# A change to a kernel

A Trainium2 kernel in Tile. Each change is traced through the code before it is run; then its result is given, and at the end why.

## The inputs

From the reference program:

~~~python
D_MODEL = 1024
BATCH = 1
SEQ = 1024
DEPTH = 1
CHUNK = 64
N_META = 16
Q_BLOCK = 128
D_MIX = D_MODEL
FOX_HEADS = 8
FOX_HEAD_DIM = 64
FOX_WIDTH = FOX_HEADS * FOX_HEAD_DIM
HG_HEADS = 4
HG_EXPAND = 128
HG_HEAD_V = (D_MIX - FOX_WIDTH) // HG_HEADS
HG_K = HG_HEADS * HG_EXPAND
HG_V = HG_HEADS * HG_HEAD_V
D_FF = -(-8 * D_MODEL // (3 * 256)) * 256
EPS = 1e-6
MASK_VALUE = -1e30
LOG_F_MIN = -30.0
IN_SIZES = (FOX_WIDTH, FOX_WIDTH, FOX_WIDTH, FOX_HEADS, HG_K, HG_K, HG_V, HG_V)
IN_COLS = sum(IN_SIZES)
kernel_name = "hymba_fox_hgrn2_hybrid_trunk"
_drawn_inputs = setup_inputs
def setup_inputs(seed: int = 0) -> dict:
    key = jax.random.key(seed)
    ks = jax.random.split(key, 14)
    nrm = lambda k, shape, s: jax.random.normal(k, shape, jnp.float32) * s
    return {
        "x": nrm(ks[0], (BATCH, SEQ, D_MODEL), 1.0),
        "meta": nrm(ks[1], (N_META, D_MODEL), 1.0),
        "norm_mix_w": 1.0 + nrm(ks[2], (DEPTH, D_MODEL), 0.02),
        "w_in": nrm(ks[3], (DEPTH, D_MODEL, IN_COLS), D_MODEL ** -0.5),
        "fox_f_bias": 2.0 + nrm(ks[4], (DEPTH, FOX_HEADS), 0.5),
        "hgrn_lb_raw": nrm(ks[5], (DEPTH, HG_K), 1.0),
        "hgrn_norm_w": 1.0 + nrm(ks[6], (DEPTH, HG_HEAD_V), 0.02),
        "w_out": nrm(ks[7], (DEPTH, D_MIX, D_MODEL), D_MIX ** -0.5),
        "norm_ffn_w": 1.0 + nrm(ks[8], (DEPTH, D_MODEL), 0.02),
        "w_ffn_gate": nrm(ks[9], (DEPTH, D_MODEL, D_FF), D_MODEL ** -0.5),
        "w_ffn_up": nrm(ks[10], (DEPTH, D_MODEL, D_FF), D_MODEL ** -0.5),
        "w_ffn_down": nrm(ks[11], (DEPTH, D_FF, D_MODEL), D_FF ** -0.5),
        "norm_final_w": 1.0 + nrm(ks[12], (D_MODEL,), 0.02),
    }
def setup_inputs(seed=0):
    import zlib
    import numpy as np
    out = dict(_drawn_inputs(seed))
    spreads = {}
    factors = {'meta': 3.198,
     'norm_mix_w': 3.728,
     'hgrn_norm_w': 6.38,
     'norm_ffn_w': 12.284,
     'norm_final_w': 8.34}
    for name, (base, spread) in spreads.items():
        noise = np.random.default_rng([zlib.crc32(name.encode()), seed]).standard_normal(out[name].shape)
        drawn = base * np.exp(spread * noise) if base else spread * noise
        out[name] = __import__('jax').numpy.asarray(drawn.astype(out[name].dtype))
    for name, factor in factors.items():
        out[name] = (out[name] * factor).astype(out[name].dtype)
    return out
~~~

## The kernel

This version passes the check below.

~~~python
from contextlib import ExitStack
import concourse.bass as bass
import concourse.tile as tile
from concourse import mybir
from concourse._compat import with_exitstack
from concourse.masks import make_identity
F32 = mybir.dt.float32
F32R = mybir.dt.float32r
I32 = mybir.dt.int32
AF = mybir.ActivationFunctionType
ALU = mybir.AluOpType
AX = mybir.AxisListType
PSUM = bass.MemoryType.PSUM
DRAM = bass.MemoryType.DRAM
P = 128
D = 1024
KT = D // P
META = 16
SEQ = 1024
L = META + SEQ
NT = SEQ // P
HEADS = 8
HD = 64
HGH = 4
DFF = 2816
FT = DFF // P
EPS = 1e-6
BIG = 1e30
ECLAMP = 2.0 ** 60
HF_MIN = -41.0
PRIO = 4000
LOG_F_MIN = -30.0
C_FQ, C_FK, C_FV, C_FF, C_HQ, C_HF, C_HI, C_HG = 0, 512, 1024, 1536, 1544, 2056, 2568, 3080
def f32(ap):
    return ap.bitcast(F32)
@with_exitstack
def hybrid_trunk(
    ctx: ExitStack,
    tc: tile.TileContext,
    x: bass.AP,
    meta: bass.AP,
    norm_mix_w: bass.AP,
    w_in: bass.AP,
    fox_f_bias: bass.AP,
    hgrn_lb_raw: bass.AP,
    hgrn_norm_w: bass.AP,
    w_out: bass.AP,
    norm_ffn_w: bass.AP,
    w_ffn_gate: bass.AP,
    w_ffn_up: bass.AP,
    w_ffn_down: bass.AP,
    norm_final_w: bass.AP,
    out: bass.AP,
):
    nc = tc.nc
    vec, act, pool, pe, sync = nc.vector, nc.scalar, nc.gpsimd, nc.tensor, nc.sync
    act.preload_act_table_set("natural_log_exp_and_others")
    dram = ctx.enter_context(tc.tile_pool(name="dram", bufs=1, space=DRAM))
    v_dram = dram.tile([NT + 1, P, HEADS, P], F32, name="v_dram")
    hv_dram = dram.tile([NT + 1, P, HGH * P], F32, name="hv_dram")
    nl_dram = dram.tile([HEADS, L], F32, name="nl_dram")
    mix_dram = dram.tile([KT, P, SEQ], F32, name="mix_dram")
    hT_dram = dram.tile([FT, P, SEQ], F32, name="hT_dram")
    h_dram = dram.tile([NT, P, D], F32, name="h_dram")
    left = lambda name, bufs=1: tc.tile_pool(name=name, bufs=bufs, side="left")
    right = lambda name, bufs=1: tc.tile_pool(name=name, bufs=bufs, side="right")
    const = ctx.enter_context(left("const"))
    ident = const.tile([P, P], F32, name="ident")
    make_identity(nc, ident)
    def keep(t, pattern, base, cm):
        pool.affine_select(out=t, in_=t, pattern=pattern, compare_op=ALU.is_ge, fill=0.0, base=base, channel_multiplier=cm)
    mbase = const.tile([P, P], F32, name="mbase")
    pool.memset(mbase, 1.0)
    mb3 = mbase.rearrange("p (a b) -> p a b", b=4)
    keep(mb3, [[4, 32], [1, 4]], 0, -1)
    keep(mb3, [[-4, 32], [0, 4]], 0, 1)
    mlev = {}
    for lev in (4, 8, 16):
        m = const.tile([P, 256], F32, name=f"mlev{lev}")
        pool.memset(m, 1.0)
        m4 = m.rearrange("p (c a b) -> p c a b", c=4, b=lev)
        keep(m4, [[0, 4], [-2 * lev, 64 // lev], [0, lev]], 0, 1)
        keep(m4, [[0, 4], [2 * lev, 64 // lev], [0, lev]], lev - 1, -1)
        mlev[lev] = m.bitcast(I32).rearrange("p (a b) -> p a b", b=lev)
    zero = const.tile([P, P], F32, name="zero")
    pool.memset(zero, 0.0)
    reset4 = const.tile([P, 512], F32, name="reset4")
    pool.memset(reset4, 1.0)
    pool.memset(reset4.rearrange("p (a b) -> p a b", b=4)[:, :, 0:1], 0.0)
    fbias = const.tile([P, HEADS], F32, name="fbias")
    sync.dma_start(out=fbias, in_=fox_f_bias[0, :].partition_broadcast(P))
    lbraw = const.tile([P, HGH], F32, name="lbraw")
    sync.dma_start(out=lbraw, in_=hgrn_lb_raw[0, :].rearrange("(h p) -> p h", p=P))
    hnw = const.tile([P, 1], F32, name="hnw")
    sync.dma_start(out=hnw, in_=hgrn_norm_w[0, :].rearrange("(p o) -> p o", o=1))
    lbe = const.tile([P, HGH], F32, name="lbe")
    vec.tensor_sub(lbe, lbraw, lbraw)
    act.activation(lbe, lbe, AF.Exp)
    lbs = const.tile([P, HGH], F32, name="lbs")
    vec.reciprocal(lbs, lbe)
    vec.tensor_mul(lbs, lbs, lbe)
    lb = const.tile([P, HGH], F32, name="lb")
    vec.tensor_sub(lb, lbs, lbs)
    omlb = const.tile([P, HGH], F32, name="omlb")
    vec.tensor_scalar(omlb, lb, -1.0, 1.0, ALU.mult, ALU.add)
    lnomlb = const.tile([P, HGH], F32, name="lnomlb")
    act.activation(lnomlb, omlb, AF.Ln)
    small = ctx.enter_context(left("small", 4))
    def rstd(ss, n, rows, width):
        v = small.tile([P, 8], F32, name="rs_v", tag="rs_v")[:rows, :width]
        y = small.tile([P, 8], F32, name="rs_y", tag="rs_y")[:rows, :width]
        t = small.tile([P, 8], F32, name="rs_t", tag="rs_t")[:rows, :width]
        vec.tensor_scalar(v, ss, 1.0 / n, EPS, ALU.mult, ALU.add)
        act.activation(y, v, AF.Ln)
        act.activation(y, y, AF.Exp, scale=-0.5)
        vec.tensor_mul(t, y, y)
        vec.tensor_mul(t, t, v)
        vec.tensor_scalar(t, t, -0.5, 1.5, ALU.mult, ALU.add)
        vec.tensor_mul(y, y, t)
        return y
    w1 = ctx.enter_context(left("w1", 2))
    uT_pool = left("uT")
    uT = uT_pool.__enter__()
    u = (uT.tile([P, KT, L], F32R, name="u_hi"), uT.tile([P, KT, L], F32R, name="u_lo"))
    ps_pool = tc.tile_pool(name="ps", bufs=2, space=PSUM)
    ps = ps_pool.__enter__()
    def bank(tag, bufs=None):
        return ps.tile([P, 512], F32, name=tag, tag=tag, **({"bufs": bufs} if bufs else {}))
    dense = lambda: bank("dense", 3)
    def split(hi, lo, src, hi_engine=None):
        if hi_engine is pool:
            pool.tensor_scalar(hi, src, 1.0, 0.0, ALU.mult, ALU.add)
        else:
            act.copy(hi, src)
        vec.tensor_sub(lo, src, f32(hi))
    def norm_transpose(u, xt, rows, wb, xn_pool, col):
        xn = xn_pool.tile([P, D], F32, name="xn", tag="xn")
        junk = xn
        ss = small.tile([P, 1], F32, name="ss", tag="ss")
        act.activation(junk[:rows], xt[:rows], AF.Square, accum_out=ss[:rows])
        r = rstd(ss[:rows], D, rows, 1)
        vec.scalar_tensor_tensor(xn[:rows], xt[:rows], r, wb[:rows], ALU.mult, ALU.mult)
        for g in range(2):
            pt = bank("tr")
            p3 = pt.rearrange("p (k t) -> p k t", t=P)
            for k in range(4):
                pe.transpose(p3[:, k, :rows], xn[:rows, (4 * g + k) * P:(4 * g + k + 1) * P], ident[:rows, :rows])
            hi = u[0][:, 4 * g:4 * g + 4, col:col + rows]
            act.copy(hi, p3[:, :, :rows])
            vec.tensor_sub(u[1][:, 4 * g:4 * g + 4, col:col + rows], p3[:, :, :rows], f32(hi))
    def load_m(c0, wsrc):
        st = w1.tile([P, KT, P], F32, name="w_st", tag="w_st")
        sync.dma_start(out=st, in_=wsrc.rearrange("(k p) c -> p k c", p=P)[:, :, c0:c0 + P])
        hi = w1.tile([P, KT, P], F32R, name="w_hi", tag="w_hi")
        lo = w1.tile([P, KT, P], F32R, name="w_lo", tag="w_lo")
        split(hi, lo, st)
        return hi, lo
    def after(ins, other):
        tc.add_manual_dep(ins.ins, other.ins.name,
                          mybir.DependencyInfo(mybir.DependencyClass.NoSync, mybir.DependencyReason.DATA), reason="order")
    def mm3(o, ah, al, bh, bl, first=True, last=True, skip=False):
        pe.matmul(o, lhsT=ah, rhs=bh, start=first, stop=False, skip_group_check=skip)
        pe.matmul(o, lhsT=ah, rhs=bl, start=False, stop=False, skip_group_check=skip)
        pe.matmul(o, lhsT=al, rhs=bh, start=False, stop=last, skip_group_check=skip)
    def form1(u, w, c0, n):
        o = dense()
        hi, lo = w
        for k in range(KT):
            mm3(o[:, :n], hi[:, k, :], lo[:, k, :], u[0][:, k, c0:c0 + n], u[1][:, k, c0:c0 + n], k == 0, k == KT - 1)
        return o[:, :n]
    FULL = ((0, 348), (348, 346), (694, 346))
    REAL = ((META, 512), (META + 512, 512))
    def load_w2(pool_, c0, n, name):
        res = []
        for j in range(4):
            st = w1.tile([P, 2, n], F32, name="w_st", tag="w_st")
            sync.dma_start(out=st, in_=w_in[0, j * 256:(j + 1) * 256, c0:c0 + n].rearrange("(k p) c -> p k c", p=P))
            hi = pool_.tile([P, 2, n], F32R, name=f"{name}h{j}", bufs=1)
            lo = pool_.tile([P, 2, n], F32R, name=f"{name}l{j}", bufs=1)
            split(hi, lo, st)
            res.append((hi, lo))
        return res
    def form2(w, col, c0, n):
        o = dense()
        for k in range(KT):
            wh, wl = w[k // 2]
            mm3(o[:, :n], u[0][:, k, col:col + P], u[1][:, k, col:col + P],
                wh[:, k % 2, c0:c0 + n], wl[:, k % 2, c0:c0 + n], k == 0, k == KT - 1)
        return o
    TILES = [(0, P, META), (NT, META, 0)] + [(t, P, META + t * P) for t in range(1, NT)]
    with right("w2h") as w2h, right("norm", 2) as npool:
        wb = npool.tile([P, D], F32, name="wb", bufs=1)
        whi = None
        for slot, rows, col in TILES:
            xt = npool.tile([P, D], F32, name="xt", tag="xt", bufs=3)
            sync.dma_start(out=xt[:rows], in_=meta if slot == NT else x[0, slot * P:(slot + 1) * P, :])
            if whi is None:
                sync.dma_start(out=wb, in_=norm_mix_w[0, :].partition_broadcast(P))
                whi = load_w2(w2h, C_HI, 512, "whi")
            norm_transpose(u, xt, rows, wb, npool, col)
            o = form2(whi, col, 0, 512)
            hvt = npool.tile([P, HGH * P], F32, name="hvt", tag="hvt")
            act.copy(hvt[:rows], o[:rows])
            sync.dma_start(out=hv_dram[slot, :rows], in_=hvt[:rows])
    fv_pool = left("fv", 2)
    fv = fv_pool.__enter__()
    hg_pool = right("hg", 2)
    hg = hg_pool.__enter__()
    def fox_v(wv, z, tiles):
        for slot, rows, col in tiles:
            oa = form2(wv, col, 0, 256)
            ob = form2(wv, col, 256, 264)
            vt = fv.tile([P, HEADS, P], F32R, name="vt", tag="vt")
            for g, o in ((0, oa), (1, ob)):
                src = o[:rows, 0:256].rearrange("p (h d) -> p h d", d=HD)
                act.copy(vt[:rows, 4 * g:4 * g + 4, 0:HD], src)
                vec.tensor_sub(vt[:rows, 4 * g:4 * g + 4, HD:P], src, f32(vt[:rows, 4 * g:4 * g + 4, 0:HD]))
            sync.dma_start(out=v_dram[slot, :rows], in_=f32(vt[:rows]))
            vec.tensor_add(z[:rows, slot, :], ob[:rows, 256:264], fbias[:rows])
    def fox_gates(z):
        az = fv.tile([P, NT + 1, HEADS], F32, name="az", bufs=1)
        act.activation(az, z, AF.Abs)
        act.activation(az, az, AF.Exp, scale=-1.0)
        act.activation(az, az, AF.Ln, bias=1.0)
        vec.tensor_scalar(z, z, 0.0, None, ALU.min)
        vec.tensor_sub(z, z, az)
        nlT = fv.tile([HEADS, L], F32, name="nlT", tag="vt")
        for (dst, slots) in ((0, (NT,)), (META, (0, 1, 2, 3)), (META + 512, (4, 5, 6, 7))):
            pt = bank("tr")
            rows = META if slots[0] == NT else P
            for j, s in enumerate(slots):
                pe.transpose(pt[:HEADS, j * P:j * P + rows], z[:rows, s, :], ident[:rows, :rows])
            act.copy(nlT[:, dst:dst + rows * len(slots)], pt[:HEADS, :rows * len(slots)])
        resetg = fv.tile([HEADS, L], F32, name="resetg", tag="vt")
        pool.memset(resetg, 1.0)
        for g in range(1, 4):
            pool.memset(resetg[:, META + 256 * g:META + 256 * g + 1], 0.0)
        vec.tensor_tensor_scan(nlT, resetg, nlT, 0.0, ALU.mult, ALU.add)
        sync.dma_start(out=nl_dram, in_=nlT)
    def hgrn_proj(h):
        g = hg.tile([P, L], F32, name="hg_g", tag="hg_g")
        nk = hg.tile([P, L], F32, name="hg_n", tag="hg_n")
        w = load_m(C_HF + h * P, w_in[0])
        for c0, n in FULL:
            o = form1(u, w, c0, n)
            xs = hg.tile([P, 512], F32, name="gx", tag="gx", bufs=1)[:, :n]
            e = hg.tile([P, 512], F32, name="ge", tag="ge")[:, :n]
            l = hg.tile([P, 512], F32, name="gs", tag="gs")[:, :n]
            gc = g[:, c0:c0 + n]
            vec.tensor_scalar(xs, o, HF_MIN, None, ALU.max)
            act.activation(e, xs, AF.Exp, scale=-1.0)
            act.activation(l, e, AF.Ln, bias=1.0)
            act.activation(gc, e, AF.Ln, bias=1.0, scale=lb[:, h:h + 1])
            vec.tensor_sub(gc, gc, l)
            vec.tensor_scalar(gc, gc, LOG_F_MIN, None, ALU.max)
            vec.scalar_tensor_tensor(nk[:, c0:c0 + n], xs, lnomlb[:, h:h + 1], l, ALU.subtract, ALU.add)
        qs, sgs = [], []
        for (c, sc, tag, lst) in ((C_HQ, float(P) ** -0.5, "hg_q", qs), (C_HG, 1.0, "hg_s", sgs)):
            w = load_m(c + h * P, w_in[0])
            for c0, n in REAL:
                o = form1(u, w, c0, n)
                e = hg.tile([P, 512], F32, name="ge", tag="ge")
                s = hg.tile([P, 512], F32, name="gs", tag="gs")
                act.activation(e, o, AF.Exp, scale=-1.0)
                pool.tensor_scalar(e, e, ECLAMP, 0.0, ALU.min, ALU.max)
                act.activation(s, e, AF.Ln, bias=1.0)
                act.activation(s, s, AF.Exp, scale=-1.0)
                q = hg.tile([P, 512], F32, name=tag, tag=tag)
                vec.scalar_tensor_tensor(q, o, sc, s, ALU.mult, ALU.mult)
                lst.append(q)
        return g, nk, qs, sgs
    def hgrn_compute(h, g, nk, qs, sgs):
        hv = hg.tile([P, NT + 1, P], F32, name="hv", tag="hv", bufs=1)
        sync.dma_start(out=hv[:, :NT, :], in_=hv_dram[:NT, :, h * P:(h + 1) * P].rearrange("t p c -> p t c"))
        sync.dma_start(out=hv[:META, NT, :], in_=hv_dram[NT, :META, h * P:(h + 1) * P])
        pm = hg.tile([P, META], F32, name="pm", tag="pm")
        vec.tensor_tensor_scan(pm, reset4[:, 1:2].to_broadcast([P, META]), g[:, :META], 0.0, ALU.mult, ALU.add)
        kdm = hg.tile([P, META], F32, name="kdm", tag="kdm")
        vec.tensor_add(kdm, pm, nk[:, :META])
        act.activation(kdm, kdm, AF.Exp, scale=-1.0, bias=pm[:, META - 1:META])
        pt = bank("tr")
        pe.transpose(pt[:META, :P], kdm, ident)
        kdmT = hg.tile([META, P], F32, name="kdmT", tag="kdmT", bufs=1)
        act.copy(kdmT, pt[:META, :P])
        pt = bank("tr")
        pe.matmul(pt[:, :P], lhsT=kdmT, rhs=hv[:META, NT, :], start=True, stop=True)
        S = hg.tile([P, P], F32, name="S", tag="S", bufs=3)
        act.copy(S, pt[:, :P])
        for un in range(2):
            col = META + 512 * un
            gu, nu, q = g[:, col:col + 512], nk[:, col:col + 512], qs[un]
            AT = hg.tile([P, 4, P], F32, name="AT", tag="AT")
            pool.memset(AT, 0.0)
            Pt = hg.tile([P, 512], F32, name="hP", tag="hP")
            vec.tensor_tensor_scan(Pt, reset4, gu, 0.0, ALU.mult, ALU.add)
            R = hg.tile([P, 512], F32, name="hR", tag="hR")
            E = hg.tile([P, 512], F32, name="hE", tag="hE")
            X = hg.tile([P, 512], F32, name="hX", tag="hX", bufs=3)
            Y = hg.tile([P, 512], F32, name="hY", tag="hY", bufs=1)
            P3 = Pt.rearrange("p (a b) -> p a b", b=4)
            E3 = E.rearrange("p (a b) -> p a b", b=4)
            R3 = R.rearrange("p (a b) -> p a b", b=4)
            vec.tensor_sub(E3, P3, P3[:, :, 1:2].to_broadcast([P, 128, 4]))
            vec.tensor_add(R, nu, E)
            act.activation(X, E, AF.Exp)
            act.activation(Y, R, AF.Exp, scale=-1.0)
            vec.tensor_sub(R3, R3, E3[:, :, 3:4].to_broadcast([P, 128, 4]))
            vec.tensor_mul(X, X, q)
            gb = bank("g")
            for c in range(4):
                pe.matmul(gb[:, c * P:(c + 1) * P], lhsT=Y[:, c * P:(c + 1) * P], rhs=X[:, c * P:(c + 1) * P], start=True, stop=True)
            vec.copy_predicated(AT, mbase.bitcast(I32).unsqueeze(1).to_broadcast([P, 4, P]), gb.rearrange("p (c t) -> p c t", t=P))
            def gram(lev, X, late):
                gb = bank("g")
                for c in range(4):
                    r = X[:, c * P:(c + 1) * P].rearrange("p (a s b) -> p a s b", s=2, b=lev)[:, :, 1, :]
                    m = pe.matmul(gb[:, c * 64:(c + 1) * 64], lhsT=X[:, c * P:(c + 1) * P], rhs=r, start=True, stop=True)
                    if c == 0:
                        after(m, late)
                g3 = gb[:, :256].rearrange("p (c t) -> p c t", t=64)
                if lev <= 16:
                    a = AT.rearrange("p c (a s b) -> p (c a) s b", s=2, b=lev)[:, :, 1, :]
                    vec.copy_predicated(a, mlev[lev], gb[:, :256].rearrange("p (a b) -> p a b", b=lev))
                elif lev == 32:
                    act.copy(AT[0:32, :, 32:64], g3[0:32, :, 0:32])
                    act.copy(AT[64:96, :, 96:128], g3[64:96, :, 32:64])
                else:
                    act.copy(AT[0:64, :, 64:128], g3[0:64, :, :])
            pending = None
            for lev in (4, 8, 16, 32, 64):
                nb = 256 // lev
                P4 = Pt.rearrange("p (a s b) -> p a s b", s=2, b=lev)
                R4 = R.rearrange("p (a s b) -> p a s b", s=2, b=lev)
                q4 = q.rearrange("p (a s b) -> p a s b", s=2, b=lev)
                X = hg.tile([P, 512], F32, name="hX", tag="hX", bufs=3)
                X4 = X.rearrange("p (a s b) -> p a s b", s=2, b=lev)
                act.activation(X4[:, :, 0, :], R4[:, :, 0, :], AF.Exp, scale=-1.0)
                act.activation(X4[:, :, 1, :], P4[:, :, 1, :], AF.Exp)
                vec.tensor_sub(R4[:, :, 0, :], R4[:, :, 0, :], P4[:, :, 1, lev - 1:lev].to_broadcast([P, nb, lev]))
                vec.tensor_add(P4[:, :, 1, :], P4[:, :, 1, :], P4[:, :, 0, lev - 1:lev].to_broadcast([P, nb, lev]))
                late = vec.tensor_mul(X4[:, :, 1, :], X4[:, :, 1, :], q4[:, :, 1, :])
                if pending is not None:
                    gram(*pending, late)
                pending = (lev, X)
            kd = hg.tile([P, 512], F32, name="hX", tag="hX", bufs=3)
            act.activation(kd, R, AF.Exp, scale=-1.0)
            act.activation(Pt, Pt, AF.Exp)
            qd = hg.tile([P, 512], F32, name="hY", tag="hY", bufs=1)
            late = vec.tensor_mul(qd, Pt, q)
            gram(*pending, late)
            pt = bank("tr")
            for c in range(4):
                pe.transpose(pt[:, c * P:(c + 1) * P], kd[:, c * P:(c + 1) * P], ident)
            kdT = hg.tile([P, 512], F32, name="hE", tag="hE")
            act.copy(kdT, pt)
            sb = bank("tr")
            for c in range(4):
                pe.matmul(sb[:, c * P:(c + 1) * P], lhsT=kdT[:, c * P:(c + 1) * P], rhs=hv[:, 4 * un + c, :], start=True, stop=True)
            ob = bank("o", 1)
            for c in range(4):
                oc = ob[:, c * P:(c + 1) * P]
                pe.matmul(oc, lhsT=AT[:, c, :], rhs=hv[:, 4 * un + c, :], start=True, stop=False)
                pe.matmul(oc, lhsT=qd[:, c * P:(c + 1) * P], rhs=S, start=False, stop=True)
                Sn = hg.tile([P, P], F32, name="S", tag="S", bufs=3)
                vec.scalar_tensor_tensor(Sn, S, Pt[:, c * P + P - 1:c * P + P], sb[:, c * P:(c + 1) * P], ALU.mult, ALU.add)
                S = Sn
            y = hg.tile([P, 512], F32, name="hE", tag="hE")
            ss = small.tile([P, 4], F32, name="oss", tag="oss")
            for c in range(4):
                act.activation(y[:, c * P:(c + 1) * P], ob[:, c * P:(c + 1) * P], AF.Square, accum_out=ss[:, c:c + 1])
            r = rstd(ss, P, P, 4)
            for c in range(4):
                act.activation(y[:, c * P:(c + 1) * P], ob[:, c * P:(c + 1) * P], AF.Copy, scale=r[:, c:c + 1])
            pt = bank("tr")
            for c in range(4):
                pe.transpose(pt[:, c * P:(c + 1) * P], y[:, c * P:(c + 1) * P], ident)
            zt = hg.tile([P, 512], F32, name="hX", tag="hX", bufs=3)
            vec.scalar_tensor_tensor(zt, pt, hnw[:, 0:1], sgs[un], ALU.mult, ALU.mult)
            sync.dma_start(out=mix_dram[4 + h, :, 512 * un:512 * un + 512], in_=zt)
    def fox_proj(p):
        KS = [fx.tile([P, L], F32R, name=f"KS{j}", tag=f"KS{j}") for j in range(2)]
        QA = [fx.tile([P, SEQ], F32R, name=f"QA{j}", tag=f"QA{j}") for j in range(2)]
        w = load_m(C_FK + p * P, w_in[0])
        for c0, n in FULL:
            o = form1(u, w, c0, n)
            for j in range(2):
                a, b = (slice(0, 64), slice(64, 128)) if j == 0 else (slice(64, 128), slice(0, 64))
                act.copy(KS[j][a, c0:c0 + n], o[a])
                vec.tensor_sub(KS[j][b, c0:c0 + n], o[a], f32(KS[j][a, c0:c0 + n]))
        w = load_m(C_FQ + p * P, w_in[0])
        for c0, n in REAL:
            o = form1(u, w, c0, n)
            q0 = c0 - META
            for j in range(2):
                a, b = (slice(0, 64), slice(64, 128)) if j == 0 else (slice(64, 128), slice(0, 64))
                act.activation(QA[j][a, q0:q0 + n], o[a], AF.Copy, scale=-0.125)
                vec.scalar_tensor_tensor(QA[j][b, q0:q0 + n], o[a], -0.125, f32(QA[j][a, q0:q0 + n]), ALU.mult, ALU.subtract)
        return KS, QA
    def fox_head_load(p, j):
        h = 2 * p + j
        vt = fx.tile([P, NT + 1, P], F32R, name=f"v{j}", tag=f"v{j}", bufs=1)
        sync.dma_start(out=f32(vt[:, :NT, :]), in_=v_dram[:NT, :, h, :].rearrange("t p c -> p t c"))
        sync.dma_start(out=f32(vt[:META, NT, :]), in_=v_dram[NT, :META, h, :])
        nl = fx.tile([P, L], F32, name=f"nl{j}", tag=f"nl{j}", bufs=1)
        sync.dma_start(out=nl, in_=nl_dram[h, :].partition_broadcast(P))
        tg = fx.tile([P, 4], F32, name=f"tg{j}", tag=f"tg{j}", bufs=2)
        vec.tensor_scalar(tg[:, 0:4], nl[:, META + 255::256], -1.0, None, ALU.mult)
        return vt, nl, tg
    CHUNKS = {144: (256,), 272: (272,), 400: (400,), 528: (264, 264), 656: (328, 328), 784: (392, 392), 912: (456, 456), 1040: (348, 346, 346)}
    def fox_group(p, j, g, KS, QA, vt, nl, tg, mixp):
        QB = fx.tile([P, 256], F32R, name="QB", tag="QB")
        qc = 256 * g
        sync.dma_start(out=f32(QB[0:64]), in_=f32(QA[64:128, qc:qc + 256]))
        sync.dma_start(out=f32(QB[64:128]), in_=f32(QA[0:64, qc:qc + 256]))
        rs = small.tile([P, 2], F32, name="rs", tag="rs")
        Ss = []
        for ii in range(2):
            i = 2 * g + ii
            n = META + P * (i + 1)
            dm = fx.tile([P, P], F32, name="dm", tag="dm")
            pool.affine_select(out=dm, in_=nl[:, n - P:n], pattern=[[-1, P]], compare_op=ALU.is_ge, fill=BIG, base=0, channel_multiplier=1)
            S = fx.tile([P, L], F32, name="S_", tag="S_", bufs=3)
            mx = small.tile([P, 4], F32, name="mx", tag="mx")
            c0, prev, m = 0, 3e38, 0
            for w in CHUNKS[n]:
                sc = bank("g")
                pe.matmul(sc[:, :w], lhsT=QA[:, P * i:P * (i + 1)], rhs=KS[:, c0:c0 + w], start=True, stop=False)
                pe.matmul(sc[:, :w], lhsT=QB[:, P * ii:P * (ii + 1)], rhs=KS[:, c0:c0 + w], start=False, stop=True)
                e = min(c0 + w, n - P)
                for a, b, bias in ((c0, e, nl[:, c0:e]), (n - P, n, dm)):
                    if b > c0 + w:
                        continue
                    vec.tensor_tensor_reduce(out=S[:, a:b], in0=sc[:, a - c0:b - c0], in1=bias, scale=1.0, scalar=prev,
                                             op0=ALU.add, op1=ALU.min, accum_out=mx[:, m:m + 1])
                    prev = mx[:, m:m + 1]
                    m += 1
                c0 += w
            act.activation(S[:, :n], S[:, :n], AF.Exp, scale=-1.0, bias=prev, accum_out=rs[:, ii:ii + 1])
            Ss.append(S)
        rr = small.tile([P, 2], F32, name="rr", tag="rr")
        vec.reciprocal(rr, rs)
        ob = bank("o", 1)
        def pv(tag, rows, nb, cols, blk):
            pt = bank("tr")
            for b in range(nb):
                for ii in range(2):
                    o = pt[:rows, b * 256 + ii * P:b * 256 + (ii + 1) * P]
                    c = cols + b * P
                    src = zero if c >= META + (2 * g + ii + 1) * P else Ss[ii][:, c:c + rows]
                    pe.transpose(o, src, ident)
            w = nb * 256
            PH = fx.tile([rows, w], F32R, name=tag + "H", tag=tag + "H", bufs=3 if rows == P else 1)
            PL = fx.tile([rows, w], F32R, name=tag + "L", tag=tag + "L", bufs=3 if rows == P else 1)
            act.copy(PH, pt[:rows, :w])
            return PH, PL, rows, nb, blk, vec.tensor_sub(PL, pt[:rows, :w], f32(PH))
        def pv_mm(PH, PL, rows, nb, blk, _, late):
            for b in range(nb):
                v = vt[:rows, blk + b, :]
                m = pe.matmul(ob[:, :256], lhsT=v, rhs=PH[:, b * 256:(b + 1) * 256], start=blk == NT, stop=False)
                if b == 0 and late is not None:
                    after(m, late)
                pe.matmul(ob[:, :256], lhsT=v, rhs=PL[:, b * 256:(b + 1) * 256], start=False, stop=blk + b == 2 * g + 1)
        pend = pv("M", META, 1, 0, NT)
        for b in range(g + 1):
            nxt = pv("P", P, 2, META + 2 * b * P, 2 * b)
            pv_mm(*pend, nxt[-1])
            pend = nxt
        pv_mm(*pend, None)
        rb = bank("tr")
        for ii in range(2):
            pe.transpose(rb[:HD, ii * P:(ii + 1) * P], rr[:, ii:ii + 1].to_broadcast([P, HD]), ident)
        t = fx.tile([HD, 256], F32, name="ot", tag="ot", bufs=1)
        act.copy(t, ob[HD:P, :256])
        vec.tensor_add(t, t, ob[0:HD, :256])
        vec.tensor_mul(mixp[j * HD:(j + 1) * HD], t, rb[:HD, :256])
        if g < 3:
            w = META + 256 * (g + 1)
            pool.tensor_scalar(nl[:, :w], nl[:, :w], 1.0, tg[:, g:g + 1], ALU.mult, ALU.add)
    def fox_compute(p, KS, QA):
        heads = [fox_head_load(p, j) for j in range(2)]
        for g in range(4):
            mixp = fx.tile([P, 256], F32, name="mixp", tag="mixp")
            for j in range(2):
                fox_group(p, j, g, KS[j], QA[j], *heads[j], mixp)
            sync.dma_start(out=mix_dram[p, :, 256 * g:256 * (g + 1)], in_=mixp)
    a = hgrn_proj(0)
    wv = load_w2(fv, C_FV, 520, "wv")
    z = fv.tile([P, NT + 1, HEADS], F32, name="z", bufs=1)
    vec.memset(z[:, NT, :], 0.0)
    for s in range(4):
        hgrn_compute(s, *a)
        if s < 3:
            a = hgrn_proj(s + 1)
        fox_v(wv, z, TILES[2 * s:2 * s + 2 if s < 3 else 9])
    fox_gates(z)
    fv_pool.__exit__(None, None, None)
    hg_pool.__exit__(None, None, None)
    fx_pool = right("fx", 2)
    fx = fx_pool.__enter__()
    for s in range(3):
        b = fox_proj(s)
        fox_compute(s, *b)
    b = fox_proj(3)
    uT_pool.__exit__(None, None, None)
    op_pool, wo_pool = left("op", 2), left("wo")
    op, wo = op_pool.__enter__(), wo_pool.__enter__()
    wos = []
    for k in range(KT):
        st = w1.tile([P, D], F32, name="w_st", tag="w_st")
        sync.dma_start(out=st, in_=w_out[0, k * P:(k + 1) * P, :])
        hi = wo.tile([P, D], F32R, name=f"woh{k}")
        lo = wo.tile([P, D], F32R, name=f"wol{k}")
        split(hi, lo, st)
        wos.append((hi, lo))
    fox_compute(3, *b)
    for t in range(NT):
        ts_ = slice(t * P, (t + 1) * P)
        mt = op.tile([P, KT, P], F32, name="mt", tag="mt", bufs=1)
        mh = op.tile([P, KT, P], F32R, name="mh", tag="mh", bufs=1)
        ml = op.tile([P, KT, P], F32R, name="ml", tag="ml", bufs=1)
        for a, b in ((4, 8), (0, 3), (3, 4)):
            sync.dma_start(out=mt[:, a:b, :], in_=mix_dram[a:b, :, ts_].rearrange("k p c -> p k c"))
            split(mh[:, a:b, :], ml[:, a:b, :], mt[:, a:b, :])
        ht = op.tile([P, D], F32, name="ht", tag="ht")
        sync.dma_start(out=ht, in_=x[0, ts_, :])
        os_ = (dense(), dense())
        order = (4, 5, 6, 7, 0, 1, 2, 3)
        for ks in (order[:7], order[7:]):
            for half in range(2):
                hs = slice(512 * half, 512 * half + 512)
                for k in ks:
                    mm3(os_[half], mh[:, k, :], ml[:, k, :], wos[k][0][:, hs], wos[k][1][:, hs], k == 4, k == 3)
        for half in range(2):
            hs = slice(512 * half, 512 * half + 512)
            vec.tensor_add(ht[:, hs], ht[:, hs], os_[half])
        sync.dma_start(out=h_dram[t], in_=ht)
    fx_pool.__exit__(None, None, None)
    blocks = {}
    def block(pool_, name):
        blocks[name] = (pool_.tile([P, 4, 512], F32R, name=f"{name}_hi"), pool_.tile([P, 4, 512], F32R, name=f"{name}_lo"))
    def put(name, t, src):
        c = slice(t * P, (t + 1) * P)
        split(blocks[name][0][:, :, c], blocks[name][1][:, :, c], src)
    u2a_pool = right("u2a")
    u2a = u2a_pool.__enter__()
    for name in ("B11", "B21", "B22"):
        block(u2a, name)
    wb2 = op.tile([P, D], F32, name="wb2", bufs=1)
    sync.dma_start(out=wb2, in_=norm_ffn_w[0, :].partition_broadcast(P))
    def norm2(t):
        ht = op.tile([P, D], F32, name="h2", tag="ht")
        sync.dma_start(out=ht, in_=h_dram[t])
        xn = op.tile([P, D], F32, name="xn", tag="xn", bufs=1)
        ss = small.tile([P, 1], F32, name="ss", tag="ss")
        act.activation(xn, ht, AF.Square, accum_out=ss)
        r = rstd(ss, D, P, 1)
        vec.scalar_tensor_tensor(xn, ht, r, wb2, ALU.mult, ALU.mult)
        s = op.tile([P, KT, P], F32, name="sT", tag="mt", bufs=1)
        for g in range(2):
            pt = bank("tr")
            for k in range(4):
                pe.transpose(pt[:, k * P:(k + 1) * P], xn[:, (4 * g + k) * P:(4 * g + k + 1) * P], ident)
            act.copy(s[:, 4 * g:4 * g + 4, :], pt.rearrange("p (k t) -> p k t", t=P))
        return s
    for t in range(4):
        s0 = norm2(t)
        put("B11", t, s0[:, :4, :])
        put("B21", t, s0[:, 4:, :])
    wo_pool.__exit__(None, None, None)
    u2b_pool = right("u2b")
    u2b = u2b_pool.__enter__()
    for name in ("T2", "T3", "T1", "T4"):
        block(u2b, name)
    for t in range(4):
        c = slice(t * P, (t + 1) * P)
        s1 = norm2(t + 4)
        b12, b22 = s1[:, :4, :], s1[:, 4:, :]
        put("B22", t, b22)
        ta = op.tile([P, KT, P], F32, name="ta", tag="mh", bufs=1)
        t1, t2 = ta[:, :4, :], ta[:, 4:, :]
        vec.tensor_sub(t1, b12, f32(blocks["B11"][0][:, :, c]))
        vec.tensor_sub(t1, t1, f32(blocks["B11"][1][:, :, c]))
        vec.tensor_sub(t2, b22, t1)
        put("T2", t, t2)
        vec.tensor_sub(b12, b22, b12)
        put("T3", t, b12)
        put("T1", t, t1)
        vec.tensor_sub(t2, t2, f32(blocks["B21"][0][:, :, c]))
        vec.tensor_sub(t2, t2, f32(blocks["B21"][1][:, :, c]))
        put("T4", t, t2)
    op_pool.__exit__(None, None, None)
    ps_pool.__exit__(None, None, None)
    ps2 = ctx.enter_context(tc.tile_pool(name="ps2", bufs=8, space=PSUM))
    fw = ctx.enter_context(left("fw", 2))
    def bank2():
        return ps2.tile([P, 512], F32, name="pb", tag="pb")
    def tmp(tag, dtype=F32, bufs=2):
        return fw.tile([P, 512], dtype, name=tag, tag=tag, bufs=bufs)
    def split_tmp(src):
        hi, lo = tmp("bh", F32R, 8), tmp("bl", F32R, 8)
        split(hi, lo, src)
        return [(hi[:, k * P:(k + 1) * P], lo[:, k * P:(k + 1) * P]) for k in range(4)]
    def product(o, a, name, first_, last, skip=False):
        bh, bl = blocks[name]
        for k in range(4):
            mm3(o, a[k][0], a[k][1], bh[:, k, :], bl[:, k, :], first_ and k == 0, last and k == 3, skip)
    for m in range(FT):
        sts = []
        for wsrc in (w_ffn_gate, w_ffn_up):
            st = w1.tile([P, KT, P], F32, name="w_st", tag="w_st")
            sync.dma_start(out=st, in_=wsrc[0].rearrange("(k p) c -> p k c", p=P)[:, :, m * P:(m + 1) * P])
            sts.append(st)
        gt, ut = sts
        hi = w1.tile([P, KT, P], F32R, name="w_hi", tag="w_hi")
        lo = w1.tile([P, KT, P], F32R, name="w_lo", tag="w_lo")
        split(hi, lo, gt)
        A1 = [(hi[:, k, :], lo[:, k, :]) for k in range(KT)]
        flat = lambda t, j: t[:, 4 * j:4 * j + 4, :].rearrange("p k c -> p (k c)")
        A11, A12, A21, A22 = flat(gt, 0), flat(gt, 1), flat(ut, 0), flat(ut, 1)
        S1, S2, S3, S4 = (tmp("sS", F32, 5) for _ in range(4))
        vec.tensor_add(S1, A21, A22)
        vec.tensor_sub(S2, S1, A11)
        vec.tensor_sub(S3, A11, A21)
        vec.tensor_sub(S4, A12, S2)
        c11 = bank2()
        product(c11, A1[:4], "B11", True, True)
        p1 = tmp("p1")
        act.copy(p1, c11)
        product(c11, A1[4:], "B21", False, True, True)
        p6 = bank2()
        product(p6, split_tmp(S2), "T2", True, True)
        vec.tensor_add(p1, p1, p6)
        p7 = bank2()
        product(p7, split_tmp(S3), "T3", True, True)
        u3 = tmp("u3")
        vec.tensor_add(u3, p1, p7)
        c12 = bank2()
        product(c12, split_tmp(S1), "T1", True, True)
        c22 = tmp("c22")
        vec.tensor_add(c22, u3, c12)
        product(c12, split_tmp(S4), "B22", False, True, True)
        vec.tensor_add(p1, p1, c12)
        p4 = bank2()
        product(p4, split_tmp(A22), "T4", True, True)
        vec.tensor_sub(u3, u3, p4)
        g0 = tmp("g0")
        act.activation(g0, c11, AF.Silu)
        vec.tensor_mul(g0, g0, u3)
        sync.dma_start(out=hT_dram[m, :, 0:512], in_=g0)
        act.activation(p1, p1, AF.Silu)
        vec.tensor_mul(p1, p1, c22)
        sync.dma_start(out=hT_dram[m, :, 512:1024], in_=p1)
    tc.keep_in_program_order(act.preload_act_table_set("natural_log_exp_and_others"))
    KEEP = range(10, FT)
    STREAM = range(0, 10)
    HEAD = [0, 10, 1, 11, 2, 12, 3, 13, 4, 14, 5, 15, 6, 16, 7, 17, 8, 18, 9]
    TAIL = [19, 20, 21]
    u2b_pool.__exit__(None, None, None)
    u2a_pool.__exit__(None, None, None)
    dk = ctx.enter_context(right("dk"))
    kept = {}
    wb3 = dk.tile([P, D], F32, name="wb3")
    sync.dma_start(out=wb3, in_=norm_final_w.partition_broadcast(P))
    def load_down(k):
        if k in kept:
            return kept[k]
        st = w1.tile([P, D], F32, name="w_st", tag="w_st")
        sync.dma_start(out=st, in_=w_ffn_down[0, k * P:(k + 1) * P, :])
        if k in KEEP:
            hi = dk.tile([P, D], F32R, name=f"dh{k}")
            lo = dk.tile([P, D], F32R, name=f"dl{k}")
            kept[k] = (hi, lo)
        else:
            hi = w1.tile([P, D], F32R, name="w_hi", tag="w_hi")
            lo = w1.tile([P, D], F32R, name="w_lo", tag="w_lo")
        split(hi, lo, st)
        return hi, lo
    def load_h(k, half):
        st = tmp("sS", F32, 5)
        sync.dma_start(out=st, in_=hT_dram[k, :, 512 * half:512 * half + 512])
        hi, lo = tmp("bh", F32R, 8), tmp("bl", F32R, 8)
        split(hi, lo, st)
        return hi, lo
    for half in range(2):
        os_ = [[bank2() for n in range(2)] for t in range(4)]
        def down(k, w, h, t):
            c = slice(t * P, (t + 1) * P)
            for n in range(2):
                hs = slice(512 * n, 512 * n + 512)
                mm3(os_[t][n], h[0][:, c], h[1][:, c], w[0][:, hs], w[1][:, hs], k == HEAD[0], k == TAIL[-1])
        for k in HEAD:
            w, h = load_down(k), load_h(k, half)
            for t in range(4):
                down(k, w, h, t)
        tail = [(k, load_down(k), load_h(k, half)) for k in TAIL]
        for t in range(4):
            tt = 4 * half + t
            ht = dk.tile([P, D], F32, name="ht", tag="ht", bufs=2)
            sync.dma_start(out=ht, in_=h_dram[tt])
            for k, w, h in tail:
                down(k, w, h, t)
            y = dk.tile([P, D], F32, name="y", tag="y", bufs=1)
            ss = small.tile([P, 2], F32, name="ss2", tag="ss2")
            for n in range(2):
                hs = slice(512 * n, 512 * n + 512)
                vec.tensor_add(ht[:, hs], ht[:, hs], os_[t][n])
                act.activation(y[:, hs], ht[:, hs], AF.Square, accum_out=ss[:, n:n + 1])
            vec.tensor_add(ss[:, 0:1], ss[:, 0:1], ss[:, 1:2])
            r = rstd(ss[:, 0:1], D, P, 1)
            for n in range(2):
                hs = slice(512 * n, 512 * n + 512)
                vec.scalar_tensor_tensor(ht[:, hs], ht[:, hs], r, wb3[:, hs], ALU.mult, ALU.mult)
                sync.dma_start(out=out[0, tt * P:(tt + 1) * P, hs], in_=ht[:, hs])
_INS = ["x", "meta", "norm_mix_w", "w_in", "fox_f_bias", "hgrn_lb_raw", "hgrn_norm_w", "w_out",
        "norm_ffn_w", "w_ffn_gate", "w_ffn_up", "w_ffn_down", "norm_final_w"]
def kernel(**inputs):
    import numpy as _np
    import concourse.bacc as _bacc
    import concourse.tile as _tile
    from concourse.bass_utils import run_bass_kernel_spmd as _run
    nc = _bacc.Bacc("TRN2", target_bir_lowering=False, num_devices=1)
    arrays, args = {}, []
    for name in _INS:
        a = _np.ascontiguousarray(inputs[name])
        arrays[f"in_{name}_dram"] = a
        args.append(nc.dram_tensor(f"in_{name}_dram", a.shape, mybir.dt.from_np(a.dtype), kind="ExternalInput").ap())
    args.append(nc.dram_tensor("out_0_dram", (1, SEQ, D), F32, kind="ExternalOutput").ap())
    with _tile.TileContext(nc) as tc:
        hybrid_trunk(tc, *args)
    r = _run(nc, [arrays], core_ids=[0])
    return r.results[0]["out_0_dram"]
~~~

## The check

Each version is built for the chip and then run in the instruction-level simulator with its race detector on. The run must end, and the outputs must be finite and agree with the reference within bounds. A version can fail by a data race, a semaphore race, a deadlock, NaN or inf, wrong values, a read of memory that it has not written, or a refusal by the build. The simulator fills memory that was never written with NaN and refuses most reads of bytes that still belong to an earlier tile. Tile gives a tile its slot at its first write; tiles of one tag take their slots in the order in which the code first writes them, while other ready work may be reordered; a deadlock over slots is found when the kernel is built.

## Change 1, to the kernel above

~~~diff
--- before.py
+++ after.py
@@ -67,26 +67,8 @@
     const = ctx.enter_context(left("const"))
     ident = const.tile([P, P], F32, name="ident")
     make_identity(nc, ident)
-    def keep(t, pattern, base, cm):
-        pool.affine_select(out=t, in_=t, pattern=pattern, compare_op=ALU.is_ge, fill=0.0, base=base, channel_multiplier=cm)
-    mbase = const.tile([P, P], F32, name="mbase")
-    pool.memset(mbase, 1.0)
-    mb3 = mbase.rearrange("p (a b) -> p a b", b=4)
-    keep(mb3, [[4, 32], [1, 4]], 0, -1)
-    keep(mb3, [[-4, 32], [0, 4]], 0, 1)
-    mlev = {}
-    for lev in (4, 8, 16):
-        m = const.tile([P, 256], F32, name=f"mlev{lev}")
-        pool.memset(m, 1.0)
-        m4 = m.rearrange("p (c a b) -> p c a b", c=4, b=lev)
-        keep(m4, [[0, 4], [-2 * lev, 64 // lev], [0, lev]], 0, 1)
-        keep(m4, [[0, 4], [2 * lev, 64 // lev], [0, lev]], lev - 1, -1)
-        mlev[lev] = m.bitcast(I32).rearrange("p (a b) -> p a b", b=lev)
     zero = const.tile([P, P], F32, name="zero")
     pool.memset(zero, 0.0)
-    reset4 = const.tile([P, 512], F32, name="reset4")
-    pool.memset(reset4, 1.0)
-    pool.memset(reset4.rearrange("p (a b) -> p a b", b=4)[:, :, 0:1], 0.0)
     fbias = const.tile([P, HEADS], F32, name="fbias")
     sync.dma_start(out=fbias, in_=fox_f_bias[0, :].partition_broadcast(P))
     lbraw = const.tile([P, HGH], F32, name="lbraw")
@@ -206,6 +188,24 @@
     fv = fv_pool.__enter__()
     hg_pool = right("hg", 2)
     hg = hg_pool.__enter__()
+    def keep(t, pattern, base, cm):
+        pool.affine_select(out=t, in_=t, pattern=pattern, compare_op=ALU.is_ge, fill=0.0, base=base, channel_multiplier=cm)
+    mbase = hg.tile([P, P], F32, name="mbase", bufs=1)
+    pool.memset(mbase, 1.0)
+    mb3 = mbase.rearrange("p (a b) -> p a b", b=4)
+    keep(mb3, [[4, 32], [1, 4]], 0, -1)
+    keep(mb3, [[-4, 32], [0, 4]], 0, 1)
+    mlev = {}
+    for lev in (4, 8, 16):
+        m = hg.tile([P, 256], F32, name=f"mlev{lev}", bufs=1)
+        pool.memset(m, 1.0)
+        m4 = m.rearrange("p (c a b) -> p c a b", c=4, b=lev)
+        keep(m4, [[0, 4], [-2 * lev, 64 // lev], [0, lev]], 0, 1)
+        keep(m4, [[0, 4], [2 * lev, 64 // lev], [0, lev]], lev - 1, -1)
+        mlev[lev] = m.bitcast(I32).rearrange("p (a b) -> p a b", b=lev)
+    reset4 = hg.tile([P, 512], F32, name="reset4", bufs=1)
+    pool.memset(reset4, 1.0)
+    pool.memset(reset4.rearrange("p (a b) -> p a b", b=4)[:, :, 0:1], 0.0)
     def fox_v(wv, z, tiles):
         for slot, rows, col in tiles:
             oa = form2(wv, col, 0, 256)
@@ -378,8 +378,9 @@
             vec.scalar_tensor_tensor(zt, pt, hnw[:, 0:1], sgs[un], ALU.mult, ALU.mult)
             sync.dma_start(out=mix_dram[4 + h, :, 512 * un:512 * un + 512], in_=zt)
     def fox_proj(p):
-        KS = [fx.tile([P, L], F32R, name=f"KS{j}", tag=f"KS{j}") for j in range(2)]
-        QA = [fx.tile([P, SEQ], F32R, name=f"QA{j}", tag=f"QA{j}") for j in range(2)]
+        fxk = fxks[p % 2]
+        KS = [fxk.tile([P, L], F32R, name=f"KS{j}", tag=f"KS{j}") for j in range(2)]
+        QA = [fxk.tile([P, SEQ], F32R, name=f"QA{j}", tag=f"QA{j}") for j in range(2)]
         w = load_m(C_FK + p * P, w_in[0])
         for c0, n in FULL:
             o = form1(u, w, c0, n)
@@ -497,9 +498,12 @@
     hg_pool.__exit__(None, None, None)
     fx_pool = right("fx", 2)
     fx = fx_pool.__enter__()
+    fxk_pools = (right("fxk1"), right("fxk0"))
+    fxks = [p_.__enter__() for p_ in fxk_pools][::-1]
     for s in range(3):
         b = fox_proj(s)
         fox_compute(s, *b)
+    fxk_pools[1].__exit__(None, None, None)
     b = fox_proj(3)
     uT_pool.__exit__(None, None, None)
     op_pool, wo_pool = left("op", 2), left("wo")
@@ -513,7 +517,21 @@
         split(hi, lo, st)
         wos.append((hi, lo))
     fox_compute(3, *b)
-    for t in range(NT):
+    fxk_pools[0].__exit__(None, None, None)
+    fx_pool.__exit__(None, None, None)
+    blocks = {}
+    def block(pool_, name):
+        blocks[name] = (pool_.tile([P, 4, 512], F32R, name=f"{name}_hi"), pool_.tile([P, 4, 512], F32R, name=f"{name}_lo"))
+    def put(name, t, src):
+        c = slice(t * P, (t + 1) * P)
+        split(blocks[name][0][:, :, c], blocks[name][1][:, :, c], src)
+    u2a_pool = right("u2a")
+    u2a = u2a_pool.__enter__()
+    for name in ("B11", "B21", "B22", "T2", "T3"):
+        block(u2a, name)
+    wb2 = op.tile([P, D], F32, name="wb2", bufs=1)
+    sync.dma_start(out=wb2, in_=norm_ffn_w[0, :].partition_broadcast(P))
+    def out_proj(t):
         ts_ = slice(t * P, (t + 1) * P)
         mt = op.tile([P, KT, P], F32, name="mt", tag="mt", bufs=1)
         mh = op.tile([P, KT, P], F32R, name="mh", tag="mh", bufs=1)
@@ -534,60 +552,63 @@
             hs = slice(512 * half, 512 * half + 512)
             vec.tensor_add(ht[:, hs], ht[:, hs], os_[half])
         sync.dma_start(out=h_dram[t], in_=ht)
-    fx_pool.__exit__(None, None, None)
-    blocks = {}
-    def block(pool_, name):
-        blocks[name] = (pool_.tile([P, 4, 512], F32R, name=f"{name}_hi"), pool_.tile([P, 4, 512], F32R, name=f"{name}_lo"))
-    def put(name, t, src):
-        c = slice(t * P, (t + 1) * P)
-        split(blocks[name][0][:, :, c], blocks[name][1][:, :, c], src)
-    u2a_pool = right("u2a")
-    u2a = u2a_pool.__enter__()
-    for name in ("B11", "B21", "B22"):
-        block(u2a, name)
-    wb2 = op.tile([P, D], F32, name="wb2", bufs=1)
-    sync.dma_start(out=wb2, in_=norm_ffn_w[0, :].partition_broadcast(P))
-    def norm2(t):
-        ht = op.tile([P, D], F32, name="h2", tag="ht")
-        sync.dma_start(out=ht, in_=h_dram[t])
-        xn = op.tile([P, D], F32, name="xn", tag="xn", bufs=1)
-        ss = small.tile([P, 1], F32, name="ss", tag="ss")
-        act.activation(xn, ht, AF.Square, accum_out=ss)
-        r = rstd(ss, D, P, 1)
-        vec.scalar_tensor_tensor(xn, ht, r, wb2, ALU.mult, ALU.mult)
-        s = op.tile([P, KT, P], F32, name="sT", tag="mt", bufs=1)
+        return ht
+    def norm2(t, ht=None):
+        if ht is None:
+            ht = op.tile([P, D], F32, name="h2", tag="h2")
+            sync.dma_start(out=ht, in_=h_dram[t])
+        s = op.tile([P, KT, P], F32, name="sT", tag="sT", bufs=1)
+        junk = s.rearrange("p k c -> p (k c)")
+        ss = small.tile([P, 2], F32, name="ss2", tag="ss2")
+        for half in range(2):
+            hs = slice(512 * half, 512 * half + 512)
+            act.activation(junk[:, hs], ht[:, hs], AF.Square, accum_out=ss[:, half:half + 1])
+        vec.tensor_add(ss[:, 0:1], ss[:, 0:1], ss[:, 1:2])
+        r = rstd(ss[:, 0:1], D, P, 1)
+        xn = op.tile([P, D], F32, name="xn", tag="h2")
         for g in range(2):
+            hs = slice(512 * g, 512 * g + 512)
+            vec.scalar_tensor_tensor(xn[:, hs], ht[:, hs], r, wb2[:, hs], ALU.mult, ALU.mult)
             pt = bank("tr")
             for k in range(4):
                 pe.transpose(pt[:, k * P:(k + 1) * P], xn[:, (4 * g + k) * P:(4 * g + k + 1) * P], ident)
             act.copy(s[:, 4 * g:4 * g + 4, :], pt.rearrange("p (k t) -> p k t", t=P))
         return s
-    for t in range(4):
-        s0 = norm2(t)
-        put("B11", t, s0[:, :4, :])
-        put("B21", t, s0[:, 4:, :])
-    wo_pool.__exit__(None, None, None)
-    u2b_pool = right("u2b")
-    u2b = u2b_pool.__enter__()
-    for name in ("T2", "T3", "T1", "T4"):
-        block(u2b, name)
-    for t in range(4):
+    def pair_a(t, s1, ta):
         c = slice(t * P, (t + 1) * P)
-        s1 = norm2(t + 4)
         b12, b22 = s1[:, :4, :], s1[:, 4:, :]
+        t1, t2 = ta[:, :4, :], ta[:, 4:, :]
         put("B22", t, b22)
-        ta = op.tile([P, KT, P], F32, name="ta", tag="mh", bufs=1)
-        t1, t2 = ta[:, :4, :], ta[:, 4:, :]
         vec.tensor_sub(t1, b12, f32(blocks["B11"][0][:, :, c]))
         vec.tensor_sub(t1, t1, f32(blocks["B11"][1][:, :, c]))
         vec.tensor_sub(t2, b22, t1)
         put("T2", t, t2)
         vec.tensor_sub(b12, b22, b12)
         put("T3", t, b12)
-        put("T1", t, t1)
         vec.tensor_sub(t2, t2, f32(blocks["B21"][0][:, :, c]))
         vec.tensor_sub(t2, t2, f32(blocks["B21"][1][:, :, c]))
-        put("T4", t, t2)
+    tas = [None] * 4
+    ht = out_proj(0)
+    for t in range(NT):
+        if t < NT - 1:
+            ht = out_proj(t + 1)
+        else:
+            wo_pool.__exit__(None, None, None)
+        s_ = norm2(t, ht if t == NT - 1 else None)
+        if t < 4:
+            put("B11", t, s_[:, :4, :])
+            put("B21", t, s_[:, 4:, :])
+        else:
+            p_, tag = ((w1, "w_hi"), (w1, "w_lo"), (op, "mt"), (op, "mh"))[t - 4]
+            tas[t - 4] = p_.tile([P, KT, P], F32, name=f"ta{t}", tag=tag, **({"bufs": 1} if p_ is op else {}))
+            pair_a(t - 4, s_, tas[t - 4])
+    u2b_pool = right("u2b")
+    u2b = u2b_pool.__enter__()
+    for name in ("T1", "T4"):
+        block(u2b, name)
+    for j, name in ((0, "T1"), (4, "T4")):
+        for t in range(4):
+            put(name, t, tas[t][:, j:j + 4, :])
     op_pool.__exit__(None, None, None)
     ps_pool.__exit__(None, None, None)
     ps2 = ctx.enter_context(tc.tile_pool(name="ps2", bufs=8, space=PSUM))
~~~

### Trace

1. Hunks in the diff's order.
   - Const: `keep`, `mbase`, `mlev4/8/16` and `reset4` leave the left pool `const`.
   - `hg`: the same code rebuilds them with `hg.tile(..., bufs=1)` after `hg` is entered.
   - `fox_proj`: KS and QA move from `fx` (2 buffers) to `fxks[p % 2]`, two right pools of one buffer each. One is closed after pair 2.
   - Before the output projection: `fxk1` and `fx` close, `u2a` opens with five blocks instead of three, and `wb2` loads earlier.
   - The projection loop becomes `out_proj(t)`, which returns `ht`.
   - `norm2` gets tags `h2` and `sT`, `ss2` of [P,2], and half-width passes. T1/T4 work is deferred: `ta` tiles are kept in `w_hi`, `w_lo`, `mt`, `mh`.
   - `u2b` now holds only T1 and T4.

2. Masks. Is any mask read outside the life of `hg`? `reset4` is read in the `pm` scan and the `Pt` scan; `mbase` and `mlev` are read in `copy_predicated`. All of these lie in `hgrn_compute`, whose last call is `s = 3`, before `hg_pool.__exit__`. `fox_gates` uses its own `resetg`, and the fox groups use `zero` and `ident`, which stay in `const`. The first reader comes after the memsets and `keep` calls in code order, and Tile places the waits. The three loop masks have distinct names (`name=f"mlev{lev}"`), as they had in `const`, where bufs was also 1 and all three lived together. So they do not share one slot.

3. KS/QA pools. `fxk_pools = (fxk1, fxk0)` is entered in that order, so `fxk0` is on top. `[::-1]` gives `fxks[0] = fxk0` and `fxks[1] = fxk1`. Pair 0 uses fxk0, pair 1 fxk1, pair 2 fxk0, pair 3 fxk1. `fxk_pools[1]`, which is fxk0, closes after `fox_compute(2)`; pair 3 does not touch it. Then fxk1 and `fx` close, in stack order. Pair 2's KS waits for the release of pair 0's, whose readers are all earlier in the code. `fxks` is bound before the first call of `fox_proj`, so the closure resolves.

4. Space with `wo`, `op` and `u2a` all open, per partition.
   - const: 512 + 512 + 8 × 32 = 1280.
   - small: nine tags × 4 × 32 = 1152.
   - w1: `w_st` is largest at [P,2,520] = 4160, so 2 × 4160 + 4 × 4096 = 24704.
   - Base: 27136.
   - op: mt, mh, ml, 2 ht, wb2, 2 h2, sT = 9 × 4096 = 36864.
   - wo: 16 × 4096 = 65536.
   - u2a: 5 × 2 × 8192 = 81920.

   The sum is 211456. The Trainium skill's SBUF page gives 224 KiB active less 16 KiB of descriptor scratch, which is about 208 KiB. The margin is about 1,400 bytes. The old peak, with `fx` beside `op` and `wo`, was 32768 + 28672 + 65536 + 83648 = 210624 and built. The new peak is 832 bytes higher, still under the stated limit. Any further small reserve of the builder is not shown; it would have to exceed about 1.3 KiB.

5. Other peaks. In the `hg` phase the 5632 bytes only change side, so the total stays at 208064. With `fx` and `fxk1` beside `op` and `wo`: 129536 + 83648 − 16512 = 196672. After `wo` closes: 64000 + 81920 + 32768 = 178688. The FFN total falls because `const` is smaller and the blocks still amount to 114688. PSUM tags remain dense 3, tr 2, g 2, o 1, which is eight banks.

6. Pipeline order. `out_proj(0)` runs, then at t=0 `out_proj(1)` and `norm2(0)`. Does `norm2(0)` use the wrong `ht`? It is passed None, because `ht if t == NT - 1 else None`, so it loads `h_dram[0]`, stored by `out_proj(0)`. At t=3, `out_proj(4)` precedes `norm2(3)`, which reads `h_dram[3]`. At t=6, `out_proj(7)` binds `ht`; at t=7 no further projection is made, and `norm2(7)` gets exactly that tile. Tag `ht` has two slots and no later allocation.

7. Slots in `norm2`. For t<7, `h2` is taken once by the load and once by `xn`: two slots. The next load waits for the old load's readers, the two Square passes and the two scaling passes, all earlier. At t=7 only `xn` is taken. `s` has one slot; its first write is the Square into `junk`. It is then overwritten by `act.copy(s[:, 4 * g:...])`, a write after write on the same bytes that Tile tracks. The next `s` waits for the puts or `pair_a` of the current one, none of which needs the next `s`. Could transposes read unwritten `xn`? For g=0 columns 0–511 are written and read; for g=1 columns 512–1023. Covered.

8. Sum of squares. Each half's `accum_out` writes its own column of `ss`, and both columns are written before `vec.tensor_add(ss[:, 0:1], ss[:, 0:1], ss[:, 1:2])`. `rstd` gets [P,1] over D, the same mean as before. Tag `ss2` keeps the [P,2] shape of the final norm.

9. The four `ta` tiles.
   - t=4 takes `w_hi`, t=5 `w_lo`: two slots each, with earlier owners from `load_m` in `fox_proj(3)`, long released.
   - t=6 takes `mt` with one slot. Its last owner is `out_proj(7)`, called earlier in that same trip, so no later projection waits behind it.
   - t=7 takes `mh`, whose last owner is also `out_proj(7)`.

   All are 4096 bytes. They live until the T1/T4 puts; the FFN's `w_hi` allocations come after these, so there is no slot cycle.

10. Values in `pair_a`. For t=4 it uses index 0, whose B11 and B21 columns were put at t=0. `t1` = b12 − B11 hi − B11 lo; `t2` = b22 − t1 goes to T2; `b12` becomes b22 − b12 and goes to T3; `t2` then loses B21 hi and lo. `t1` is not changed afterwards, so the deferred T1 put has the old value. The final loop pairs `(0, "T1")` with columns 0–3 and `(4, "T4")` with 4–7, matching `t1` and `t2`. All sixteen puts of T1, T4, T2 and T3 cover columns 0–511.

11. Pool exits. `wo` closes at t=7 after the last projection and before `op`, so the left stack is in order. `u2b` overlaps the old `wo` bytes: the right side reaches down to 98304 while `wo` spanned 64000–129536. Its first writes must wait for the matmuls of `out_proj(7)`, which need nothing from `u2b`. `u2b` is closed before `u2a` later on.

12. Operands. VectorE and ScalarE still take SBUF tiles, or one PSUM tile, as in `act.copy(s...)`. No GpSimd instruction gains a PSUM operand. The split into F32R tiles is written by the same `act.copy` and `tensor_sub` pair.

13. Weighing. No ordering, value or stale-read fault appears. The riskiest point is the SBUF total of 211456 against about 208 KiB, closed by the sum in step 4, with a refusal by the build as the residual risk. The riskiest new access is the late read of `tas`, closed by `put(name, t, tas[t][:, j:j + 4, :])` standing before any reuse of its tags. The forecast is a pass.

Verdict before the run: it passes the check (chance of passing: 85 in 100).

### Result

The version passed the check.

## Why change 1 passed

A near version deadlocked:

~~~text
DeadlockException: Deadlock detected!
Tile w_st_8098 (needed by I-8099, InstDMACopy from kernel.py::630) is waiting for a slot of tag 'w_st' (without tag= or offset=, a tile's tag is its name) of pool 'w1' (bufs=2); all of that tag's slots are held by w_st_7957, w_st_7959.
Tile mt_7815 (needed by I-7818, InstDMACopy from kernel.py::540) is waiting for a slot of tag 'mt' (without tag= or offset=, a tile's tag is its name) of pool 'op' (bufs=1); all of that tag's slots are held by ta6_7802.
If the tiles on a line above must be live at the same time, raise bufs= for their tag or give some of them another tag.
  line 747, in kernel: with _tile.TileContext(nc) as tc:
~~~

From that version to this one:

~~~diff
--- before.py
+++ after.py
@@ -589,7 +589,9 @@
         vec.tensor_sub(t2, t2, f32(blocks["B21"][1][:, :, c]))
     tas = [None] * 4
+    ht = out_proj(0)
     for t in range(NT):
-        ht = out_proj(t)
-        if t == NT - 1:
+        if t < NT - 1:
+            ht = out_proj(t + 1)
+        else:
             wo_pool.__exit__(None, None, None)
         s_ = norm2(t, ht if t == NT - 1 else None)
~~~

The place most easily broken was the borrowing of single-slot tags for tiles that live past the loop. At t=6 `(op, "mt")` gives `ta6` the only `mt` slot. `ta6` is read last by the T1/T4 `put` calls after the loop, so nothing frees the slot before then. Any `out_proj` called after that write would need `mt` and wait for those puts.

`ht = out_proj(t + 1)` keeps it right: `out_proj(7)` runs in trip 6, before `ta6` is allocated, and trip 7 calls no projection. `ta7` likewise takes `mh` only after `out_proj(7)`.

The near version called `out_proj(t)` in its own trip. There `out_proj(7)` stood after `ta6`, needing `mt` for its DMA, while the deferred puts stood behind it. The message says so: `mt_7815` waits for a slot "held by ta6_7802". By step 11's addresses the puts cannot run ahead either: they write `u2b` blocks that take over `wo` bytes, which `out_proj(7)` must read first. The message does not print that link. The message's `w_st` line is likely a consequence: gate/up loads that ran ahead and whose holders cannot be consumed. The message does not show that chain.

The deciding rule comes from the message and the check's text: tiles of one tag are first written in code order, and when all of that tag's slots are held the next one waits. That version gave no program, so it says nothing about a chip.

The trace in hindsight. The forecast was right. Step 9 decided it: `mt`'s "last owner is `out_proj(7)`, called earlier in that same trip, so no later projection waits behind it". That is the exact difference from the near version.

The recounts agree: 27136 + 36864 + 65536 + 81920 = 211456, leaving about 1,400 under about 208 KiB; the earlier `fx` peak is 210624; the `hg` phase is 208064; PSUM is 3 + 2 + 2 + 1 = 8 banks.

Step 4 left open an unseen builder reserve above about 1.3 KiB; the pass settles that the build accepts the layout. Step 11's addresses rest on the right side starting at 212992, which is not printed. The trace named no fault.

To carry over. When a software-pipelined loop lends a one-slot tag to a tile that is read only after the loop, check that every allocation of that tag by the loop's own work stands, in code order, before the lending write; otherwise the later one waits on a reader that stands behind it.
